# A change to a kernel

A Trainium2 kernel in raw Bass. Each change is traced through the code before it is run; then its result is given, and at the end why.

## The inputs

From the reference program:

~~~python
D_MODEL = 1024
BATCH = 1
SEQ = 1024
DEPTH = 2
CHUNK = 64
Q_BLOCK = 128
HEAD_DIM = 64
ROT_DIM = HEAD_DIM // 4
ROPE_THETA = 500000.0
EPS = 1e-6
N_FOX_HEADS = 8
N_DSA_HEADS = 8
N_IDX_HEADS = 8
IDX_DIM = 64
TOPK_MAX = 256
FOX_W = N_FOX_HEADS * HEAD_DIM
DSA_W = N_DSA_HEADS * HEAD_DIM
EVEN_SIZES = (FOX_W, FOX_W, FOX_W, N_FOX_HEADS,
              DSA_W, HEAD_DIM, HEAD_DIM,
              N_IDX_HEADS * IDX_DIM, IDX_DIM, N_IDX_HEADS)
EVEN_IN = FOX_W * 3 + N_FOX_HEADS + DSA_W + 2 * HEAD_DIM + N_IDX_HEADS * IDX_DIM + IDX_DIM + N_IDX_HEADS
EVEN_MIX = FOX_W + DSA_W
N_SWA_HEADS = 16
N_SWA_KV = 2
WINDOW = 128
WINDOW_CHUNKS = WINDOW // CHUNK
ODD_SIZES = (N_SWA_HEADS * HEAD_DIM, N_SWA_KV * HEAD_DIM, N_SWA_KV * HEAD_DIM)
ODD_IN = N_SWA_HEADS * HEAD_DIM + 2 * N_SWA_KV * HEAD_DIM
ODD_MIX = N_SWA_HEADS * HEAD_DIM
D_FF = 2816
CONV_W = 3
N_EVEN = (DEPTH + 1) // 2
N_ODD = DEPTH // 2
kernel_name = 'hybrid_fox_dsa_swa_convffn'
F32 = jnp.float32
def setup_inputs(seed: int = 0) -> dict:
    key = jax.random.key(seed)
    ks = jax.random.split(key, 16)
    n = jax.random.normal
    x = n(ks[0], (BATCH, SEQ, D_MODEL), F32)
    positions = (jax.random.randint(ks[1], (BATCH, 1), 0, 4096)
                 + jnp.arange(SEQ)[None, :]).astype(jnp.int32)
    norm_gains = 1.0 + 0.05 * n(ks[2], (DEPTH, 4, D_MODEL), F32)
    even_w_in = n(ks[3], (N_EVEN, D_MODEL, EVEN_IN), F32) * D_MODEL ** -0.5
    even_b_forget = 3.0 + 0.5 * n(ks[4], (N_EVEN, N_FOX_HEADS), F32)
    even_w_out = n(ks[5], (N_EVEN, EVEN_MIX, D_MODEL), F32) * EVEN_MIX ** -0.5
    odd_w_qkv = n(ks[6], (N_ODD, D_MODEL, ODD_IN), F32) * D_MODEL ** -0.5
    odd_sinks = 0.5 * n(ks[7], (N_ODD, N_SWA_HEADS), F32)
    odd_w_out = n(ks[8], (N_ODD, ODD_MIX, D_MODEL), F32) * ODD_MIX ** -0.5
    ffn_w_in = n(ks[9], (DEPTH, D_MODEL, 2 * D_FF), F32) * D_MODEL ** -0.5
    ffn_conv_w = n(ks[10], (DEPTH, CONV_W, 2 * D_FF), F32) * CONV_W ** -0.5
    ffn_conv_b = 0.01 * n(ks[11], (DEPTH, 2 * D_FF), F32)
    ffn_w_out = n(ks[12], (DEPTH, D_FF, D_MODEL), F32) * D_FF ** -0.5
    return {'x': x, 'positions': positions, 'norm_gains': norm_gains,
            'even_w_in': even_w_in, 'even_b_forget': even_b_forget, 'even_w_out': even_w_out,
            'odd_w_qkv': odd_w_qkv, 'odd_sinks': odd_sinks, 'odd_w_out': odd_w_out,
            'ffn_w_in': ffn_w_in, 'ffn_conv_w': ffn_conv_w, 'ffn_conv_b': ffn_conv_b,
            'ffn_w_out': ffn_w_out}
def setup_inputs(seed=0):
    import zlib
    import numpy as np
    out = dict(_drawn_inputs(seed))
    spreads = {}
    factors = {'odd_sinks': 8.0, 'ffn_conv_b': 4.343}
    for name, (base, spread) in spreads.items():
        noise = np.random.default_rng([zlib.crc32(name.encode()), seed]).standard_normal(out[name].shape)
        drawn = base * np.exp(spread * noise) if base else spread * noise
        out[name] = __import__('jax').numpy.asarray(drawn.astype(out[name].dtype))
    for name, factor in factors.items():
        out[name] = (out[name] * factor).astype(out[name].dtype)
    return out
~~~

## The kernel

This version passes the check below. Parts that the changes do not touch are left out, as marked.

~~~python
from contextlib import ExitStack
from itertools import accumulate
import numpy as np
import concourse.bass as bass
from concourse import mybir
F32 = mybir.dt.float32
F32R = mybir.dt.float32r
BF16 = mybir.dt.bfloat16
I32 = mybir.dt.int32
U32 = mybir.dt.uint32
ALU = mybir.AluOpType
ACT = mybir.ActivationFunctionType
AX = mybir.AxisListType
P = 128
T = 1024
D = 1024
KT = D // P
TB = T // P
HALF = 512
HD = 64
CHUNK = 64
# ... lines 22 to 25 left out
NH = 8
# ... lines 27 to 33 left out
K_ID, K_TRI, K_SWA, K_DSA1, K_CHUNK = 0, 128, 256, 512, 640
K_FREQ, K_EPS, K_ONE, K_NROW, K_BIT, K_END = 768, 769, 770, 771, 780, 812
def constants():
# ... lines 37 to 42 left out
    kk = np.arange(2 * P)[None, :] // CHUNK - 2
# ... lines 44 to 56 left out
class Stage:
    used = []
    def __init__(self, nc, name):
        self.nc, self.name, self.ctx = nc, name, ExitStack()
    def __enter__(self):
        return self
    def __exit__(self, *a):
        return self.ctx.__exit__(*a)
    def sb(self, name, shape, dt=F32, side="left"):
        return self.ctx.enter_context(self.nc.sbuf_tensor(f"{self.name}_{name}", shape, dt, side=side))
    def ps(self, name, shape):
        return self.ctx.enter_context(self.nc.psum_tensor(f"{self.name}_{name}", shape, F32))
    def sem(self, name):
        Stage.used.append(self.nc.alloc_semaphore(f"{self.name}_{name}"))
        return Stage.used[-1]
    @staticmethod
    def recycle(nc):
        nc.clear_and_free_semaphores(Stage.used)
        nc.all_engine_barrier()
        Stage.used = []
class Halves:
    def __init__(self, hi, lo):
        self.hi, self.lo = hi, lo
# ... lines 80 to 88 left out
def halves(r):
    return slice(HD * r, HD * r + HD), slice(HD * (1 - r), HD * (1 - r) + HD)
# ... lines 91 to 99 left out
def swap_halves(sp, dst, src, landed):
    for base in (0, HD):
        for r in range(2):
            to, of = base + ROT // 2 * r, base + ROT // 2 * (1 - r)
            sp.dma_start(dst[to:to + ROT // 2, :], src[of:of + ROT // 2, :]).then_inc(landed, 16)
def in_order(text):
    return [(w.rstrip("0123456789"), int(w[len(w.rstrip("0123456789")):])) for w in text.split()]
LAST_STEPS = in_order(
    "step0 corner0 step1 corner1 first0 step2 mix0 first1 step3 add0 step4 corner2 second0 step5 mix1 first2 step6 scale0 step7 add1 "
# ... lines 109 to 116 stand in the diff
    FV_AT = (2, 3, 0, 1)
    EARLY = 2
    def __init__(self, st, w):
        self.raw = [st.sb(f"raw{s}", [P, KT, P], side="right") for s in range(2)]
        self.w_hi, self.w_lo = st.sb("w_hi", [P, 4, KT, P], F32R, side="right"), st.sb("w_lo", [P, 4, KT, P], F32R, side="right")
        self.prod = [st.ps(f"prod{s}", [P, T]) for s in range(2)]
# ... lines 123 to 126 left out
    def pieces(self, n):
        if n == self.N_KEY:
            return [(C_IK, HD, 0), (C_DK, HD, HD)]
        if n == self.N_MISC:
            return [(C_FLOG, 32, 0), (C_IW - 24, 32, 32), (C_DV, HD, HD)]
# ... lines 132 to 139 left out
        for c, width, to in self.pieces(n):
# ... lines 141 to 151 left out
    def first_half(self, pe, n, k, act):
        out = self.prod[n][:, 0:HALF]
# ... lines 154 to 156 left out
def setup_stage(nc, block, g, x, positions, norm_gains, conv_w, conv_b, b_forget, consts, gain, act, fw):
    with Stage(nc, "setup") as st:
# ... lines 159 to 161 left out
        grow = st.sb("grow", [P, D])
# ... lines 163 to 167 left out
        ps = [st.ps(f"ps{i}", [P, KT, P]) for i in range(2)]
        pt = fw.prod[1][:, HALF:T]
        const_in, x_in, small_in, pos_in = st.sem("const_in"), [st.sem(f"x_in{b}") for b in range(TB)], st.sem("small_in"), st.sem("pos_in")
        gain_in = st.sem("gain_in")
# ... lines 172 to 177 left out
        def _(sp):
            xv = x[0].rearrange("(b p) d -> p b d", p=P)
            for b in range(TB):
                sp.dma_start(xin[:, b, :], xv[:, b, :]).then_inc(x_in[b], 16)
                if b == 0:
                    sp.dma_start(g.const[:], consts).then_inc(const_in, 16)
# ... lines 184 to 196 left out
            sp.wait_ge(turns_out, 48)
            sp.wait_ge(plain, 2)
            for r in (0, ROT // 2, HD, HD + ROT // 2):
                sp.dma_start(g.sin[r:r + ROT // 2, :], g.turn_dram[0 if r % HD else 2]).then_inc(fw.turns_in, 16)
# ... lines 201 to 211 stand in the diff
            def root(b):
                sc.wait_ge(x_in[b], 16)
                if b:
                    sc.wait_ge(sq_done, b)
                sc.activation(junk[:], xin[:, b, :], ACT.Square, accum_out=ss[:, b:b + 1]).then_inc(sq_done, 1)
                sc.wait_ge(sq_done, b + 1)
                sc.activation(std[:, b:b + 1], ss[:, b:b + 1], ACT.Sqrt, bias=g.const[:, K_EPS:K_EPS + 1],
                              scale=1.0 / D).then_inc(std_done, 1)
            sc.wait_ge(const_in, 16)
            sc.activation(warm[:], g.const[:, K_ONE:K_ONE + 1], ACT.Sqrt)
# ... lines 222 to 237 left out
        def _(pe):
            pe.wait_ge(const_in, 16)
            ident = g.const[:, K_ID:K_ID + P]
            for b in range(TB):
# ... lines 242 to 244 left out
                for k in range(KT):
                    mm = pe.transpose(ps[b % 2][:, k, :], h[:, b % 2, k * P:(k + 1) * P], ident)
# ... lines 247 to 260 left out
        def _(dve):
            steps = [0]
            def link(ins):
                steps[0] += 1
                ins.then_inc(ang_step, 1)
                dve.wait_ge(ang_step, steps[0])
# ... lines 267 to 291 left out
            dve.wait_ge(gain_in, 16)
# ... lines 293 to 321 left out
def even_front_stage(nc, block, g, fw, act, fqk, dq, fv, kk, dv, iw, isc, packs, select, rounds, pre, heads):
    N_KEY, N_MISC, N_IQ, N_FQK, N_DQ, N_FV = fw.N_KEY, fw.N_MISC, fw.N_IQ, fw.N_FQK, fw.N_DQ, fw.N_FV
    ROPED = [N_KEY] + [N_IQ + i for i in range(4)] + [N_DQ + i for i in range(4)]
    BLOCKS = range(2, TB)
    NB = len(BLOCKS)
    steps = [(h, b) for h in range(NH) for b in BLOCKS]
# ... lines 328 to 344 left out
    with Stage(nc, "front") as st:
# ... lines 346 to 376 left out
        def _(sp):
# ... lines 378 to 401 left out
            sp.dma_start(pre.negc[0][:], g.negc_dram[0:1, :].partition_broadcast(P)).then_inc(pre_bias, 16)
        @block.scalar
        def _(sc):
            def hi(n):
                fw.hi(sc, n)
            def take(n):
# ... lines 408 to 410 left out
                if n == N_FQK + 1:
                    sc.wait_ge(summed, len(steps))
                if n == N_FQK + 2:
                    sc.wait_ge(dots_done, len(steps))
                if n == N_FQK + 4:
                    sc.wait_ge(stored, 16)
                if n == N_FQK + 6:
                    sc.wait_ge(summed, len(steps))
# ... lines 419 to 436 left out
            for r in range(2):
                sc.activation(k_hi[HD * r:HD * r + HD, :], kk[0:HD, :], ACT.Copy).then_inc(key_hi, 1)
# ... lines 439 to 444 left out
            sc.activation(forget, forget, ACT.Ln, bias=g.const[0:NH, K_ONE:K_ONE + 1]).then_inc(forget_exp, 1)
# ... lines 446 to 457 left out
            def pre_pack(b):
# ... lines 459 to 461 left out
                if b < 2:
                    pack_hi(sc, pre.q[h], heads[h][0], h % 2).then_inc(pre_hi, 1)
                elif b == 2:
                    sc.activation(pre.mask_id[:], ident, ACT.Copy).then_inc(pre_hi, 1)
                    sc.activation(pre.mask[:], g.const[:, K_TRI:K_TRI + P], ACT.Copy).then_inc(pre_hi, 1)
                elif b <= 6:
                    own, other = halves(h % 2)
                    if b < 6:
                        sc.activation(pre.k_hi[h][own if b % 2 else other, :], heads[h][2][own, :], ACT.Copy).then_inc(pre_hi, 1)
# ... lines 471 to 480 left out
            for b in range(TB):
                sc.wait_ge(ones_set, b + 2)
                sc.wait_ge(fv_done, b + 1)
                sc.activation(fv[:, b, :, 0:HD], fv_ps(b).rearrange("p (h d) -> p h d", h=NH), ACT.Copy).then_inc(fv_taken, 1)
# ... lines 485 to 492 left out
        def _(pool):
            pool.wait_ge(fw.act_ready, TB)
            pool.memset(rot_in_fqk, 0.0).then_inc(cleared, 1)
            pool.memset(dv[:, :, HD:VW], 1.0).then_inc(ones_set, 1)
            for n in [*range(2, BY_DVE[0]), *range(BY_DVE[-1] + 1, fw.N_ALL)]:
# ... lines 498 to 500 left out
                if n == N_DQ:
                    pool.wait_ge(dots_done, len(steps))
                    pool.memset(rot_in_fv, 0.0).then_inc(cleared, 1)
            def set_ones(b):
                pool.wait_ge(rope_done, ROPED.index(N_DQ) + 1 + min(3, (NH * VW * (b + 1) - 1) // T))
                pool.memset(fv[:, b, :, HD:VW], 1.0).then_inc(ones_set, 1)
            def pre_query(h, r):
                pool.wait_ge(pre_hi, h + 1)
                pool.wait_ge(select.minus_ready, r + 1)
                pack_lo(pool, pre.q[h], heads[h][0], h % 2).then_inc(pre_lo, 1)
            def pre_keys(h, i, r):
                own = halves(h % 2)[0]
                pool.wait_ge(pre_hi, 2 * h + 5)
                pool.wait_ge(select.minus_ready, r + 1)
# ... lines 515 to 615 left out
        def _(dve):
# ... lines 617 to 633 left out
            def take_misc():
                v = bank("turn", N_MISC)[:].rearrange("p (b c) -> p b c", b=TB)
                dve.wait_ge(misc_turned, 1)
                dve.tensor_copy(dv[:, :, 0:HD], v[:, :, HD:P]).then_inc(misc_taken, 1)
                dve.tensor_scalar(iw[:], v[:, :, HD - NH:HD], float(NH ** -0.5), None, ALU.mult).then_inc(misc_taken, 1)
# ... lines 639 to 666 left out
            for r in range(2):
                dve.wait_ge(key_hi, r + 1)
                dve.tensor_tensor(k_lo[HD * r:HD * r + HD, :], kk[0:HD, :], k_hi[0:HD, :].bitcast(F32), ALU.subtract).then_inc(key_lo, 1)
# ... lines 670 to 691 left out
            dve.wait_ge(summed, len(steps))
# ... lines 693 to 703 left out
    pre.hi_done, pre.lo_done, pre.bias_in, pre.fv_done, pre.fv_taken = pre_hi, pre_lo, pre_bias, fv_done, fv_taken
FIRST_ROPED = 13
SIGNS_BY_TILE = (0, 2, 4, 6, 8, 10, 12, 14, 16, 18, 20)
EARLY_ROUNDS = 26
KB = 1024
class OddFront:
# ... lines 710 to 712 left out
    PAIRS, ROWS = 4, 8
# ... lines 714 to 719 left out
    def __init__(self, nc, g, st, base, act, new_act, w, sinks, early, w_mix, mix_rows, x_src, x_mid, gains, ps, stats, x_in, x_out, gain_in,
# ... lines 721 to 723 left out
        self.x_src, self.x_mid, self.gains, self.ps = x_src, x_mid, gains, ps
        self.x_in, self.x_out, self.gain_in = x_in, x_out, gain_in
# ... lines 726 to 767 left out
        self.S, self.TR = ([ps[i][:, HALF * h:HALF * h + HALF] for h in range(2)] for i in (0, 1))
        self.O, self.U, self.Y = ps[2][:, 0:HALF], ps[2][:, HALF:T], ps[3]
# ... lines 770 to 777 left out
        self.T_ready, self.copied, self.O_ready, self.den_ready, self.inv_ready, self.O_taken = (
            st.sem(x) for x in ("T_ready", "copied", "O_ready", "den_ready", "inv_ready", "O_taken"))
# ... lines 780 to 821 left out
    def sync(self, sp, load_up):
# ... lines 823 to 832 left out
        for n in range(self.EARLY, self.N_ALL):
# ... lines 834 to 837 left out
            if n == self.EARLY + 1:
                sp.dma_start(self.sink[:].rearrange("p i s -> p (i s)"), self.sinks.partition_broadcast(P)).then_inc(self.sink_in, 16)
# ... lines 840 to 842 left out
        for k in range(KT):
            for i, r in enumerate(self.mix_rows(k)):
                sp.dma_start(self.mraw[k][HD * i:HD * i + HD, :], self.w_mix[r:r + HD, :]).then_inc(self.m_in[k], 16)
        sp.wait_ge(self.q_lo, 32)
        sp.wait_ge(self.v_turned, 2)
        sp.dma_start(self.g1[:], self.gains[0].partition_broadcast(P)).then_inc(self.gain_in, 16)
        sp.dma_start(self.g2[:], self.gains[1].partition_broadcast(P)).then_inc(self.gain_in, 16)
# ... lines 850 to 860 left out
    def scalar(self, sc, split_w):
# ... lines 862 to 873 left out
        def pack_keys():
            sc.wait_ge(self.rope_done, 1)
            for kv in range(2):
                for r in range(2):
                    sc.activation(self.k_hi[kv][HD * r:HD * r + HD, :], self.dest(N_KEY)[HD * kv:HD * kv + HD, :], ACT.Copy).then_inc(self.key_hi, 1)
# ... lines 879 to 893 left out
        def copy(n):
# ... lines 895 to 898 left out
            sc.activation(self.pT[n % 2][0:nk].rearrange("p a b -> p (a b)"), self.TR[n % 2][0:nk, :], ACT.Copy).then_inc(self.copied, 1)
# ... lines 900 to 979 left out
    def gpsimd(self, pool):
# ... lines 981 to 986 left out
        pool.memset(self.v_even[:, :, :, HD:VW], 1.0).then_inc(self.ones_set, 1)
        pool.memset(self.v_odd[:, :, :, HD:VW], 1.0).then_inc(self.ones_set, 1)
# ... lines 989 to 1013 left out
    def tensor(self, pe):
# ... lines 1015 to 1066 left out
        def values(n):
# ... lines 1068 to 1073 left out
            if n >= 1:
                pe.wait_ge(self.O_taken, n)
# ... lines 1076 to 1105 left out
    def turn_parts(self, pe, n):
        ident = self.g.const[:, K_ID:K_ID + P]
        for kind, i in self.slot_uses(n):
# ... lines 1109 to 1115 left out
            if kind == "o":
                pe.wait_ge(self.O_taken, 4 * b + 2 * half + 2)
# ... lines 1118 to 1127 left out
    def vector(self, dve, up_lo):
# ... lines 1129 to 1164 left out
        def normalise(n):
# ... lines 1166 to 1170 left out
            dve.tensor_tensor(one(self.den), sums[:, :, HD:VW], one(self.es), ALU.add).then_inc(self.den_ready, 1)
# ... lines 1172 to 1176 left out
            dve.tensor_tensor(self.o[:, c % 2, 4 * kv:4 * kv + 4, :], sums[:, :, 0:HD], one(self.inv).to_broadcast([P, self.PAIRS, HD]),
                              ALU.mult).then_inc(self.O_taken, 1)
# ... lines 1179 to 1189 left out
        def first(b):
            if b == 0:
                dve.wait_ge(self.gain_in, 32)
# ... lines 1193 to 1228 left out
        for i, v in enumerate((self.v_even, self.v_odd)):
            blocks = TB - i
            dve.wait_ge(self.v_turned, i + 1)
            dve.tensor_copy(v[:, :, :, 0:HD], self.aux[i][:, 0:blocks * P].rearrange("p (b h d) -> p b h d", b=blocks, h=2)).then_inc(self.v_taken, 1)
# ... lines 1233 to 1256 left out
class Selection:
    ROUNDS = 31
    ORDER = (7, 2, 6, 3, 5, 4)
    BLOCKS = range(2, TB)
# ... lines 1261 to 1399 left out
    def late_chores(self, rounds):
        return 7 * rounds + 8 + self.nb + 1 + 6 * self.nb
    def chore_work(self, i, rounds):
        if i < 7 * rounds:
            k = i % 7
            return 200 + WIDTH[self.ORDER[k]] if k < 6 else 750
        i -= 7 * rounds
# ... lines 1407 to 1413 left out
    def late_chore(self, dve, i, rounds):
        r, k = divmod(i, 7)
        if r < rounds:
            if k < 6:
                self.count_candidate(dve, self.ORDER[k])
            else:
                self.decide(dve, self.ROUNDS - rounds + r, self.need)
        elif i < 7 * rounds + 8:
            self.next_number(dve, i - 7 * rounds)
        elif i <= 7 * rounds + 8 + self.nb:
            self.restore(dve, i - 7 * rounds - 8)
        else:
            b, k = divmod(i - 7 * rounds - 9 - self.nb, 6)
            self.finish(dve, b + 2, k)
class EarlyHeads:
    def __init__(self, nc, k_at, q_at, bias_at):
        def at(nm, shape, dt, offset):
            return nc.alloc_sbuf_tensor_at(f"pre_{nm}", shape, dt, offset=offset)
        self.k_hi = [at(f"k_hi{i}", [P, T], F32R, k_at + 4 * KB * i) for i in range(2)]
        self.k_lo = [at(f"k_lo{i}", [P, T], F32R, k_at + 4 * KB * (2 + i)) for i in range(2)]
        self.q = [at(f"q{i}", [P, T], F32R, q_at + 4 * KB * i) for i in range(2)]
        self.negc = [at(f"negc{i}", [P, T], F32, bias_at + 4 * KB * i) for i in range(2)]
        self.mask_id, self.mask = (at(x, [P, P], F32R, bias_at + 8 * KB + 4 * P * i) for i, x in enumerate(("mask_id", "mask")))
        self.q_at, self.q_end = q_at, q_at + 8 * KB
        self.bias_at = bias_at
def causal_stage(nc, block, g, heads, dsa_keys, spare, steps, select, rounds, pre):
    parts = [(n, c, min(x["nk"], c + HALF)) for n, x in enumerate(steps) for c in range(0, x["nk"], HALF)]
    N, NPARTS = len(steps), len(parts)
    first = [next(j for j, p in enumerate(parts) if p[0] == n) for n in range(N)]
    last = [j - 1 for j in first[1:]] + [NPARTS - 1]
    RING, TURNS, AHEAD, EXP_AHEAD, NP, ROWS, GRP = 4, 2, 6, 4, 6, 8, 4
    BEHIND, PT = 2, 4
    HEADS = len(heads)
    FOX_PARTS = first[TB * NH]
    KEYS_AFTER = 4
    fox = lambda n: steps[n]["h"] < NH
    by_dve = [not fox(n) and c > 0 for n, c, e in parts]
    dve_upto = [sum(by_dve[:j + 1]) for j in range(NPARTS)]
    with Stage(nc, "mix") as st:
        TR = [st.ps(f"TR{s}", [P, HALF]) for s in range(TURNS)]
        O = [st.ps(f"O{s}", [P, 512]) for s in range(2)]
        S = [st.ps(f"S{s}", [P, HALF]) for s in range(RING)]
        prob = st.sb("prob", [P, NP, T])
        pT = st.sb("probT", [P, PT, HALF])
        low = st.sb("low", [P, ROWS, 2])
        rs = st.sb("rs", [P, ROWS])
        st.sb("q_room", [P, (pre.q_end - nc.sbuf_base) // 4])
        q, k_hi, k_lo, negc, mask_id, mask = pre.q, list(pre.k_hi), list(pre.k_lo), pre.negc, pre.mask_id, pre.mask
        k_hi.append(st.sb("k_hi2", [P, T], F32R))
        assert nc.sbuf_base <= pre.bias_at
        k_lo.append(nc.alloc_sbuf_tensor_at("mix_k_lo2", [P, T], F32R, offset=spare[0]))
        select.rank, select.eq = (nc.alloc_sbuf_tensor_at(f"mix_{x}", [P, T], F32, offset=at) for x, at in zip(("rank", "eq"), spare[1:]))
        S_ready, S_taken, exp_done, T_ready = (st.sem(x) for x in ("S_ready", "S_taken", "exp_done", "T_ready"))
        copied_act, copied_dve, summed, rs_ready, O_taken = (st.sem(x) for x in ("copied_act", "copied_dve", "summed", "rs_ready", "O_taken"))
# ... lines 1468 to 1471 left out
        chores = select.late_chores(rounds)
        CHORE_PARTS = first[TB * NH + TB - 1]
        spare_time = list(accumulate(4 * (e - c) + 20 if j >= AHEAD + BEHIND else 0 for j, (n, c, e) in enumerate(parts[:CHORE_PARTS])))
        work = [0] + list(accumulate(select.chore_work(i, rounds) for i in range(chores)))
        due = [sum(w * spare_time[-1] < work[-1] * t for w in work[:-1]) for t in spare_time]
        for b in range(2, TB):
            at = first[TB * NH + b] - 1
            due[at] = max(due[at], chores - 6 * (TB - 1 - b))
        due = list(accumulate(due, max))
        def key_slot(h):
            return h % 2 if h < NH else 2
        def bias(n, c, e):
            return negc[steps[n]["h"] % 2][:, c:e] if fox(n) else steps[n]["bias"][:, c:e]
        def pack_head_hi(act, h, what):
            x, r, k = heads[h]
# ... lines 1487 to 1495 left out
        def pack_sparse_keys(act, r):
            act.activation(k_hi[2][HD * r:HD * r + HD, :], dsa_keys, ACT.Copy).then_inc(key_hi, 1)
        def pack_head_lo(engine, h):
            x, r, k = heads[h]
            if h >= 3:
                engine.wait_ge(lo_packed, h - 2)
            if h < NH:
# ... lines 1503 to 1516 left out
        for h in range(2, HEADS):
            begin = first[TB * (h - 1)] - AHEAD + 1
            for i, what in enumerate(("own", "other", "query") if h < NH else ("query",)):
# ... lines 1520 to 1529 left out
        def _(sp):
            sp.wait_ge(pre.fv_done, TB)
            for h in range(1, NH):
                if h >= 2:
                    sp.wait_ge(S_taken, last[TB * (h - 1) - 1] + 1)
                sp.dma_start(negc[h % 2][:], g.negc_dram[h:h + 1, :].partition_broadcast(P)).then_inc(negc_in[h % 2], 16)
        @block.gpsimd
        def _(pool):
            own, other = halves(1)
            pool.wait_ge(pre.lo_done, 5)
            pool.wait_ge(first_other, 1)
            for c in range(0, T, T // 4):
                w = slice(c, c + T // 4)
                lo = pool.tensor_tensor(k_lo[1][other, w], heads[1][2][own, w], k_hi[1][own, w].bitcast(F32), ALU.subtract)
            lo.then_inc(first_other, 1)
            for h in range(2, HEADS):
                pack_head_lo(pool, h)
                if h == KEYS_AFTER:
                    pool.wait_ge(key_hi, 2)
                    for r in range(2):
                        pool.tensor_tensor(k_lo[2][HD * r:HD * r + HD, :], dsa_keys, k_hi[2][HD:P, :].bitcast(F32), ALU.subtract).then_inc(key_lo, 1)
            pool.wait_ge(lo_packed, HEADS - 2)
        @block.tensor
        def _(pe):
            def scores(j):
                n, c, e = parts[j]
                h, b, ks = steps[n]["h"], steps[n]["b"], key_slot(steps[n]["h"])
                if j == first[TB * h] and h < 2:
                    pe.wait_ge(pre.hi_done, h + 6)
                    pe.wait_ge(pre.lo_done, h + 4)
# ... lines 1560 to 1565 left out
                if j >= RING:
                    pe.wait_ge(S_taken, j - RING + 1)
                out, queries = S[j % RING][:, 0:e - c], q[h % 2][:, b * P:(b + 1) * P]
                pe.matmul(out, queries, k_hi[ks][:, c:e], start=True, stop=False)
                if fox(n) and e == steps[n]["nk"]:
                    pe.matmul(S[j % RING][:, e - c - P:e - c], mask_id[:], mask[:], start=False, stop=False)
                pe.matmul(out, queries, k_lo[ks][:, c:e], start=False, stop=True).then_inc(S_ready, 1)
            def turn(j):
                n, c, e = parts[j]
                pe.wait_ge(exp_done, n + 1)
                if j >= TURNS:
                    wait_copied(pe, j - TURNS)
                for k in range(c, e, P):
                    mm = pe.transpose(TR[j % TURNS][:, k - c:k - c + P], prob[:, n % NP, k:k + P], g.const[:, K_ID:K_ID + P])
                mm.then_inc(T_ready, 1)
            def values(j):
                n, c, e = parts[j]
                grp, i = divmod(n, GRP)
                wait_copied(pe, j)
                if i == 0 and c == 0 and grp >= 2:
                    pe.wait_ge(O_taken, grp - 1)
                for k in range(c, e, P):
                    mm = pe.matmul(O[grp % 2][:, i * VW:(i + 1) * VW], pT[:, j % PT, k - c:k - c + P], steps[n]["v"](k // P),
                                   start=k == 0, stop=k + P == steps[n]["nk"])
# ... lines 1590 to 1592 left out
            pe.wait_ge(pre.fv_taken, TB)
            for j in range(NPARTS + BEHIND):
                if j + AHEAD < NPARTS:
                    scores(j + AHEAD)
                if j < NPARTS:
# ... lines 1598 to 1603 stand in the diff
                nk = steps[n]["nk"]
                act.wait_ge(S_taken, last[n] + 1)
                act.activation(prob[:, n % NP, 0:nk], prob[:, n % NP, 0:nk], ACT.Exp,
                               bias=low[:, n % ROWS, last[n] - first[n]:last[n] - first[n] + 1], scale=-1.0).then_inc(exp_done, 1)
            def copy(j):
# ... lines 1609 to 1612 left out
                act.activation(pT[:, j % PT, 0:e - c], TR[j % TURNS][:, 0:e - c], ACT.Copy).then_inc(copied_act, 1)
            done = 0
            for j in range(NPARTS):
                if j == 2:
                    own, other = halves(1)
                    act.activation(k_hi[1][other, :], heads[1][2][own, :], ACT.Copy).then_inc(first_other, 1)
# ... lines 1619 to 1630 left out
        def _(dve):
            def bias_max(j):
# ... lines 1633 to 1637 left out
                if fox(n) and n % TB == 0 and n:
                    dve.wait_ge(negc_in[steps[n]["h"] % 2], 16 * ((steps[n]["h"] + 1) // 2))
                if i:
                    dve.wait_ge(S_taken, j)
                elif TB * NH + 2 <= n < TB * NH + TB:
                    select.settle(dve)
                dve.tensor_tensor_reduce(prob[:, n % NP, c:e], S[j % RING][:, 0:e - c], bias(n, c, e), -0.125,
                                         low[:, n % ROWS, i - 1:i] if i else BIG, ALU.add, ALU.min,
                                         low[:, n % ROWS, i:i + 1]).then_inc(S_taken, 1)
            def copy(j):
# ... lines 1648 to 1651 left out
                dve.tensor_copy(pT[:, j % PT, 0:e - c], TR[j % TURNS][:, 0:e - c]).then_inc(copied_dve, 1)
            def normalise(grp):
                x, r = steps[grp * GRP], grp * GRP % ROWS
                dve.wait_ge(summed, last[grp * GRP + GRP - 1] + 1)
                sums = O[grp % 2][:, 0:GRP * VW].rearrange("p (s c) -> p s c", c=VW)
                inv = rs[:, r:r + GRP].rearrange("p (s c) -> p s c", c=1)
                dve.reciprocal(inv, sums[:, :, HD:HD + 1]).then_inc(rs_ready, 1)
                dve.wait_ge(rs_ready, grp + 1)
                dve.tensor_tensor(x["o"][:, x["b"]:x["b"] + GRP, x["col"]:x["col"] + HD], sums[:, :, 0:HD],
                                  inv.to_broadcast([P, GRP, HD]), ALU.mult).then_inc(O_taken, 1)
            dve.wait_ge(pre.bias_in, 16)
            groups = chore = 0
            for j in range(NPARTS + AHEAD + BEHIND + 1):
                if j < NPARTS:
# ... lines 1666 to 1674 left out
            dve.wait_ge(O_taken, N // GRP)
# ... lines 1676 to 1680 left out
def trunk_stage(nc, g, name, layer, act, w_mix, mix_rows, w_in, w_out, gains, x_src, x_mid, x_dst, onward, ps, odd_mixer=None, ahead=None, heads=None):
# ... lines 1682 to 1684 left out
    NP = 7 * NS
    A11, S2, S1, S3, A12, S4, A22 = range(7)
    DT = FT // 2
# ... lines 1688 to 1700 left out
    if odd_mixer:
        G, SMALL, RING, Y, RAW = base, base + 90 * KB, base + 90 * KB + 512, base + 114 * KB + 512, base + 122 * KB + 512
        odd_input, act = act, act_halves(nc, "odd_act", base + 130 * KB + 512)
    else:
        RING, RAW, Y, G = base, base + 24 * KB, base + 32 * KB, base + 40 * KB
        SMALL = base + 128 * KB
# ... lines 1707 to 1752 left out
    s4_lo, s4_hi = (at(f"s4_{x}", [P, DT, HALF], F32R, G + a * KB) for a, x in ((0, "lo"), (44, "hi")))
    wt = at("wt", [P, DT, HALF], F32, R)
    c2 = at("c2", [P, TB // 2, D], F32, R + 32 * KB)
    c11 = at("c11", [P, TB // 2, HALF], F32, Y)
# ... lines 1757 to 1763 left out
    H = [slice(h * HALF, (h + 1) * HALF) for h in range(2)]
# ... lines 1765 to 1770 left out
    ident = g.const[:, K_ID:K_ID + P]
    with Stage(nc, name) as st:
        st.sb("arena", [P, (194 * KB + 512 if odd_mixer else 129 * KB) // 4])
        raw_in = [st.sem(f"raw_in{i}") for i in range(2 if odd_mixer else 4)]
        gain_in = [st.sem(f"gain_in{i}") for i in range(2)]
# ... lines 1776 to 1804 left out
        odd = odd_mixer and OddFront(nc, g, st, base, odd_input, act, *odd_mixer, w_mix, mix_rows, x_src, x_mid, gains, ps,
                                     ([ss1, ss2], [std1, std2], [inv1, inv2]), x_in, x_out, gain_in[0],
                                     sq1, iv1, sq2, iv2, mixed, summed, h_ready)
        FIRST_STEPS = in_order("heads0 heads1 mix0 mix1 heads2 heads3 mix2 heads4 heads5 mix3 heads6 heads7 mix4 mix5 mix6 mix7")
        heads_bank = lambda b: ps[2 + b % 2].rearrange("p (k c) -> p k c", k=KT)
        last_in = lambda n, ring: n + (NP - 1 - n) // ring * ring
        slot_free = lambda u: last_in(2 + u, NW) + 1
        MIXES = 0 if odd else TB
        if ahead:
            next_in, next_hi, next_lo = [st.sem(f"next_in{i}") for i in range(2)], st.sem("next_hi"), st.sem("next_lo")
# ... lines 1815 to 1821 stand in the diff
        def out_bank(p, b):
            return ps_bank(out_bank_index(p, b))
        def turn_bank(i):
            return ps_bank(TURN_AT[i])
        def wait_turn_bank(eng, i):
# ... lines 1827 to 1857 left out
        for q in range(-1, steps_of(P3)):
            early = {P7: "t3", P6: "t2", P4: "t4", P5: "t1"}.get((q + 1) // DT)
            late = {P1: "s3", P7: "s2", P6: "s1", P4: "s4"}.get(q // DT)
            for kind, j in ((early, (q + 1) % DT), (late, q % DT)):
# ... lines 1862 to 1884 left out
        with nc.Block() as block:
            @block.sync
            def _(sp):
                def load_gains(i, norm, first, second):
                    sp.dma_start(norm.g1[:], first.partition_broadcast(P)).then_inc(gain_in[i], 16)
                    if second is not None:
                        sp.dma_start(norm.g2[:], second.partition_broadcast(P)).then_inc(gain_in[i], 16)
# ... lines 1892 to 1900 left out
                def load_up(u):
                    if u >= 2:
                        sp.wait_ge(up_lo, u - 1)
                    elif odd:
                        sp.wait_ge(odd.O_taken, odd.NG)
# ... lines 1906 to 2018 left out
                for n in range(TB + 4, 2 * TB):
                    for i in range(2 if ahead and n == TB + 4 else 0):
                        w, columns = ahead
                        sp.wait_ge(step_done, steps_of(P3) + WHOLE)
                        sp.dma_start(next_raw[i][:], w.rearrange("(k p) c -> p k c", p=P)[:, :, columns[i]:columns[i] + P]).then_inc(next_in[i], 16)
                    load_x(n)
            @block.scalar
            def _(sc):
# ... lines 2027 to 2238 left out
                for what, b in LAST_STEPS:
# ... lines 2240 to 2249 left out
                    elif what == "next" and ahead:
                        sc.wait_ge(next_in[b], 16)
                        sc.wait_ge(step_done, steps_of(P3) + WHOLE)
                        sc.activation(next_w[0][b][:], next_raw[b][:], ACT.Copy).then_inc(next_hi, 1)
# ... lines 2254 to 2256 left out
            def _(pool):
# ... lines 2258 to 2284 left out
                for q in range(BY_POOL):
                    pool.wait_ge(a_hi, q + 1)
                    pool.tensor_tensor(a_slot(q)[1], a_source(q), a_slot(q)[0].bitcast(F32), ALU.subtract).then_inc(a_lo, 1)
                    pool.wait_ge(b_hi, q + 1)
# ... lines 2289 to 2295 stand in the diff
                    pe.wait_ge(h_ready, n + 1)
                    for k in range(KT):
                        mm = pe.transpose(dst[:, k * P:(k + 1) * P], n_mid.h[n % 2][:, k * P:(k + 1) * P], ident)
                    mm.then_inc(turned, 1)
                def up_half(u, h, between=None):
                    for k in range(KT):
                        if between is not None and k == KT // 2:
                            between()
                        mm = three_passes(pe, [ps[u % 4][:, H[h]]], whi[u % 3][:, k, :], wlo[u % 3][:, k, :],
                                          [act.hi[h][:, k, :]], [act.lo[h][:, k, :]], k == 0, k == KT - 1)
                    return mm
                def up_tile(u):
# ... lines 2308 to 2314 left out
                    for k in range(KT):
                        mm = three_passes(pe, [ps[u % 4][:, h] for h in H], whi[u % 3][:, k, :], wlo[u % 3][:, k, :],
# ... lines 2317 to 2371 left out
                            pe.wait_ge(o11_done, i + 1)
                        for k in range(4):
                            c = (4 * (i % 2) + k) * P
                            mm = pe.transpose(turn_bank(i)[:, k * P:(k + 1) * P], out_h_of(b)[:, c:c + P], ident)
                        mm.then_inc(out_turned, 1)
# ... lines 2377 to 2383 stand in the diff
                def mix_block(b, ks):
                    for k in ks:
                        if b == 0:
                            pe.wait_ge(mlo_done, k + 1)
                        mm = three_passes(pe, [ps[b % 2][:, h] for h in H], act.block(act.hi, b)[:, k, :], act.block(act.lo, b)[:, k, :],
                                          [mhi[:, k, h] for h in H], [mlo[:, k, h] for h in H], k == 0, k == KT - 1)
                    return mm
                def mix_blocks():
# ... lines 2392 to 2401 left out
                    for b in range(2, TB):
# ... lines 2403 to 2405 left out
                        if b == 2:
                            pe.wait_ge(o_lo, TB)
                            turn(0, ps[2])
                        if b == 3:
                            turn(1, ps[3])
                        if b >= 3:
                            pe.wait_ge(lo_done, b - 2)
                            turn(b - 1, ps[2 + (b - 1) % 2])
# ... lines 2414 to 2419 left out
                    turn(TB - 1, ps[2 + (TB - 1) % 2])
# ... lines 2421 to 2424 left out
                if odd:
# ... lines 2426 to 2435 left out
                    pe.wait_ge(odd.O_taken, odd.NG)
# ... lines 2437 to 2460 left out
                for i in range(2 if ahead else 0):
                    pe.wait_ge(next_lo, i + 1)
# ... lines 2463 to 2475 left out
            def _(dve):
                def mix(n, src):
                    if n == 0:
                        dve.wait_ge(gain_in[0], 32)
# ... lines 2480 to 2635 left out
                def out_mix(b):
                    n = TB + b
                    if b == 0:
                        dve.wait_ge(gain_in[1], 32 if onward else 16)
# ... lines 2640 to 2762 left out
    return next_w if ahead else None
def build(nc, x, positions, norm_gains, even_w_in, even_b_forget, even_w_out, odd_w_qkv, odd_sinks, odd_w_out,
# ... lines 2765 to 2767 left out
    Stage.used = []
    g = G()
    with Stage(nc, "main") as st:
        g.const = st.sb("const", [P, K_END])
# ... lines 2772 to 2774 left out
        g.bf = st.sb("bf", [NH, 16])
        g.negc_dram = nc.dram_tensor("negc_dram", [NH, T], F32).ap()
# ... lines 2777 to 2780 left out
        const, TRI, CH = g.const, K_TRI, K_CHUNK
        row = lambda l, n: norm_gains[l, n:n + 1, :]
        def halves_of(scope, side):
            return Halves(*([scope.sb(f"{p}{h}", [P, KT, HALF], F32R, side=side) for h in range(2)] for p in ("hi", "lo")))
        o = Stage(nc, "o")
        bias = Stage(nc, "sel")
        isc = bias.sb("isc", [P, PACK[-1] + WIDTH[-1]], side="right")
        select = Selection(bias, g, isc)
        eh = Stage(nc, "e_h")
        act = halves_of(eh, "right")
        act_at = nc.sbuf_top
        wring = Stage(nc, "wring")
        fw = FrontWeights(wring, even_w_in[0])
        with nc.Block() as block:
            setup_stage(nc, block, g, x, positions, norm_gains, ffn_conv_w, ffn_conv_b, even_b_forget, consts, row(0, 0), act, fw)
            with Stage(nc, "even") as ev:
                fv_at = -(-nc.sbuf_base // 32) * 32
                fv = ev.sb("fv", [P, TB, NH, VW])
                fqk_at = -(-nc.sbuf_base // 32) * 32
                fqk = ev.sb("fqk", [P, 8, T])
                dq = ev.sb("dq", [P, 4, T])
                kk = ev.sb("kk", [P, T])
                dv = ev.sb("dv", [P, TB, VW])
                iw = ev.sb("iw", [P, TB, NH])
                pack_at = [fv_at + 4096 * i for i in range(4)] + [fqk_at + 4096 * i for i in (2, 3)]
                k_hi, k_lo, *qp = [nc.alloc_sbuf_tensor_at(f"even_{nm}", [P, T], F32R, offset=at)
                                   for nm, at in zip(("ik_hi", "ik_lo", "q0", "q1", "q2", "q3"), pack_at)]
                early = EARLY_ROUNDS
                heads = [(fqk[:, h // 2, :], h % 2, fqk[:, 4 + h // 2, :]) for h in range(NH)]
                heads += [(dq[:, h // 2, :], h % 2, None) for h in range(NH)]
                pre = EarlyHeads(nc, act_at + 48 * KB, act_at - 8 * KB, act_at + 16 * KB)
                even_front_stage(nc, block, g, fw, act, fqk, dq, fv, kk, dv, iw, isc, (qp, k_hi, k_lo), select, early, pre, heads)
                wring.__exit__(None, None, None)
                eh.__exit__(None, None, None)
                o_dsa, o_fox = (o.sb(x, [P, TB, D // 2], side="right") for x in ("o_dsa", "o_fox"))
                dsa_bias = lambda b: (const[:, K_CHUNK:K_CHUNK + P] if b == 0 else const[:, K_DSA1:K_DSA1 + 2 * P] if b == 1
                                      else isc[:, packed(b)])
                steps = [dict(h=h, b=b, nk=(b + 1) * P, col=h * HD, o=o_fox, v=lambda kt, h=h: fv[:, kt, h, :])
                         for h in range(NH) for b in range(TB)]
                steps += [dict(h=NH + h, b=b, nk=(b + 1) * P, col=h * HD, o=o_dsa, v=lambda kt: dv[:, kt, :], bias=dsa_bias(b))
                          for h in range(NH) for b in range(TB)]
                causal_stage(nc, block, g, heads, kk[HD:P, :], [fqk_at + 4 * KB * i for i in (1, 0, 4)], steps, select, select.ROUNDS - early, pre)
        with Stage(nc, "rest") as rs:
            act = act_halves(nc, "rest", -(-nc.sbuf_base // 32) * 32)
            rs.sb("act", [P, 16 * KT * P])
            o.__exit__(None, None, None)
            bias.__exit__(None, None, None)
            Stage.recycle(nc)
            trunk_ps = Stage(nc, "trunk")
            ps = [trunk_ps.ps(f"ps{i}", [P, T]) for i in range(4)]
            early = trunk_stage(nc, g, "l0", 0, act, even_w_out[0], lambda k: [P * k], ffn_w_in, ffn_w_out, (row(0, 1), row(0, 2), row(0, 3), row(1, 0)),
                        x[0], x_mid, x_odd, True, ps, ahead=(odd_w_qkv[0], OddFront.COLUMN), heads=(o_fox, o_dsa))
            Stage.recycle(nc)
        trunk_stage(nc, g, "l1", 1, act, odd_w_out[0], lambda k: [HD * (4 * (k // 2) + k % 2), HD * (4 * (k // 2) + 2 + k % 2)], ffn_w_in, ffn_w_out, (row(1, 1), row(1, 2), row(1, 3), None),
                        x_odd, x_mid, out[0], False, ps, odd_mixer=(odd_w_qkv[0], odd_sinks, early))
        trunk_ps.__exit__(None, None, None)
_INS = ['x', 'positions', 'norm_gains', 'even_w_in', 'even_b_forget', 'even_w_out', 'odd_w_qkv', 'odd_sinks',
        'odd_w_out', 'ffn_w_in', 'ffn_conv_w', 'ffn_conv_b', 'ffn_w_out']
# ... lines 2839 to 2848 left out
~~~

## The check

Each version is built for the chip and then run in the instruction-level simulator with its race detector on. The run must end, and the outputs must be finite and agree with the reference within bounds. A version can fail by a data race, a semaphore race, a deadlock, NaN or inf, wrong values, a read of memory that it has not written, or a refusal by the build. The simulator fills memory that was never written with NaN and refuses most reads of bytes that still belong to an earlier tile.

## Change 1, to the kernel above

~~~diff
--- before.py
+++ after.py
@@ -109,8 +109,8 @@
     "step8 corner3 second1 step9 mix2 first3 step10 scale1 "
     "step11 left0 left1 step12 left2 add2 square0 square1 step13 left3 second2 mix3 square2 step14 add3 step15 square3 second3 scale2 bias0 "
     "step16 step17 step18 scale3 step19 step20 step21 "
-    "split0 first4 mix4 split1 next0 add4 second4 scale4 first5 mix5 split2 next1 add5 second5 scale5 first6 mix6 split3 add6 second6 scale6 "
-    "first7 mix7 split4 add7 second7 scale7 split5 split6 split7")
+    "split0 first4 mix4 split1 next0 add4 first5 mix5 split2 second4 scale4 next1 add5 first6 mix6 split3 second5 scale5 add6 "
+    "first7 split4 second6 mix7 scale6 add7 split5 second7 scale7 split6 split7")
 class FrontWeights:
     N_KEY, N_MISC, N_IQ, N_FQK, N_DQ, N_FV = 0, 1, 2, 6, 14, 18
     N_ALL = N_FV + 4
@@ -201,11 +201,11 @@
                 sp.dma_start(g.cos[r:r + ROT // 2, :], g.turn_dram[1]).then_inc(fw.turns_in, 16)
         @block.scalar
         def _(sc):
+            sc.dma_start(grow[:], gain.partition_broadcast(P)).then_inc(gain_in, 16)
             sc.dma_start(freq[:], consts[:, K_FREQ:K_FREQ + 2]).then_inc(pos_in, 16)
             chunks = positions.rearrange("a (c q) -> (a c) q", q=P // 2)
             for f in range(ROT // 2):
                 sc.dma_start(pos_i[ROT * f:ROT * f + ROT, :], chunks).then_inc(pos_in, 16)
-            sc.dma_start(grow[:], gain.partition_broadcast(P)).then_inc(gain_in, 16)
             def hi(b):
                 sc.wait_ge(turned, b + 1)
                 sc.activation(act.block(act.hi, b), ps[b % 2][:], ACT.Copy).then_inc(hi_done, 1)
@@ -1598,6 +1598,11 @@
                     turn(j)
                 if j >= BEHIND:
                     values(j - BEHIND)
+            pe.wait_ge(S_taken, NPARTS)
+            pe.wait_ge(O_taken, TB * NH // GRP)
+            for b in range(2):
+                for k in range(HALF // P):
+                    pe.transpose(S[2 * b][:, k * P:(k + 1) * P], steps[0]["o"][:, b, k * P:(k + 1) * P], g.const[:, K_ID:K_ID + P])
         @block.scalar
         def _(act):
             def exp(n):
@@ -1815,7 +1820,7 @@
             next_raw = [at(f"next_raw{i}", [P, KT, P], F32, unit(2 + i)) for i in range(2)]
             next_w = [[at(f"next_{part}{i}", [P, KT, P], F32R, unit(u + j)) for i, u in enumerate((0, 4))] for j, part in enumerate(("hi", "lo"))]
         Y_AT, X_AT = (5, 6, 7, 0), (2, 1, 3, 4)
-        TURN_IN = [(0, 2), (0, 7), (1, 5)]
+        TURN_IN = [(0, 2), (1, 1), (1, 6)]
         TURN_AT = [5, 6, 7, 0] + [5, 6, 7] * 4
         def ps_bank(i):
             return ps[i // 2][:, H[i % 2]]
@@ -2289,7 +2294,9 @@
                     pool.tensor_tensor(b_slot(q)[1], b_source(q), b_slot(q)[0].bitcast(F32), ALU.subtract).then_inc(b_lo, 1)
                 for i in range(2 if ahead else 0):
                     pool.wait_ge(next_hi, i + 1)
-                    pool.tensor_tensor(next_w[1][i][:], next_raw[i][:], next_w[0][i][:].bitcast(F32), ALU.subtract).then_inc(next_lo, 1)
+                    for k in range(0, KT, 2):
+                        lo = pool.tensor_tensor(next_w[1][i][:, k:k + 2], next_raw[i][:, k:k + 2], next_w[0][i][:, k:k + 2].bitcast(F32), ALU.subtract)
+                    lo.then_inc(next_lo, 1)
             @block.tensor
             def _(pe):
                 def turn(n, dst):
@@ -2377,7 +2384,7 @@
                 def turn_heads(b):
                     if b >= 2:
                         pe.wait_ge(o_lo, b - 1)
-                    for k in range(KT):
+                    for k in range(HALF // P if b < 2 else 0, KT):
                         part, c = heads[k * P // HALF], k * P % HALF
                         mm = pe.transpose(heads_bank(b)[:, k, :], part[:, b, c:c + P], ident)
                     mm.then_inc(o_turned, 1)
~~~

### Trace

1. The hunks in order.
- `LAST_STEPS`: the tail is reordered; `secondN` and `scaleN` move later for blocks 4 to 7, and `split4`, `split5` shift.
- `setup_stage` scalar queue: the `grow` DMA (`gain_in`) moves ahead of the `freq` and `pos_i` DMAs (`pos_in`).
- `causal_stage` tensor block: two waits (`S_taken`, `O_taken`), then 8 transposes from `o_fox` into `S[0]` and `S[2]`, with no increment.
- `TURN_IN`: `(0, 7), (1, 5)` become `(1, 1), (1, 6)`.
- Trunk GpSimd: the `next_w[1][i]` subtract is split into four ops over `k:k + 2`, with `next_lo` on the last.
- `turn_heads`: for `b < 2`, `k` runs 4..7 instead of 0..7.

2. What the last hunk now needs. `heads_bank(b)` is `ps[2 + b % 2]` viewed as `[P, 8, 128]`, and `heads=(o_fox, o_dsa)`. For `k` = 0..3, `k * P // HALF` = 0, so those transposes turned `o_fox`. For `b` = 0 and 1 they are gone. Columns 0:512 of `ps[2]` and `ps[3]` must therefore already hold the turned `o_fox` blocks, written in the previous stage under the names `S[0]` and `S[2]`.

3. Do the banks coincide? A `[P, T]` fp32 tensor takes 4 KiB per partition, which is two banks. The four trunk tensors `ps0..ps3` fill all eight banks.
- With allocation rising from bank 0, `ps[2]` is banks 4-5 and `ps[3]` is banks 6-7.
- In `causal_stage`, `TR` takes two `[P, 512]` banks (0, 1), `O` takes two (2, 3), and `S` takes four (4, 5, 6, 7).
- So `S[0]` is bank 4, the first half of `ps[2]`, and `S[2]` is bank 6, the first half of `ps[3]`.
- This assumes `fw.prod` is released first, which `wring.__exit__` does before `causal_stage`; eight banks leave no room otherwise.
- With allocation from the top down, `S[0]` would be the second half of `ps[2]`, and the layout would be wrong too.

Under the rising order the addresses agree.

4. The source of the new transposes. `steps[0]["o"]` is `o_fox`, `[P, TB, 512]` in SBUF; the slices `[:, b, k*128:(k+1)*128]` for `k` 0..3 stay within it. It is written by `normalise` on VectorE, which ends in `.then_inc(O_taken, 1)`. The fox steps number `TB * NH` = 64, so they form 16 groups of `GRP` = 4. `pe.wait_ge(O_taken, TB * NH // GRP)` waits for 16. Only VectorE increments `O_taken`, one per group, so 16 covers groups 0..15. Blocks 0 and 1 of head h belong to group 2h, at most 14. The total reaches `N // GRP` = 32, so the wait can be met. This read is ordered.

5. The destination. Blocks have `nk` = 128..1024. Blocks 0..3 give one part each and blocks 4..7 give two, so each head has 12 parts and `NPARTS` = 16 × 12 = 192. `bias_max(j)` reads `S[j % RING]` and increments `S_taken` once per part. The last reads of `S[0]` and `S[2]` are at j = 188 and 190. `pe.wait_ge(S_taken, NPARTS)` waits for 192 and covers both. The scores matmuls into those banks finished before those reads.

The remaining VectorE work reads `O` (banks 2, 3) and `TR` (banks 0, 1), so no bank is shared. An fp32 transpose from SBUF into an F32 PSUM tensor, with the identity as operand, is legal. Four packed into one bank accumulate nothing. Within the stage this closes.

6. Who writes those bytes under the name that reads them? After the block ends, `Stage(nc, "mix")` has released `mix_S0` and `mix_S2`. `Stage.recycle(nc)` then runs `all_engine_barrier`, and `trunk_ps.ps(f"ps{i}", [P, T])` creates new tensors `trunk_ps0..3`. `FIRST_STEPS` begins `heads0 heads1 mix0`.
- For `b` = 0, `turn_heads` writes `heads_bank(0)[:, 4:8, :]`, columns 512:1024 of `trunk_ps2`, then increments `o_turned`.
- For `b` = 1 it does the same on `trunk_ps3`.
- Columns 0:512 of both receive no write under the trunk names from these two `turn_heads` calls.
- `mix_block` writes `ps[b % 2]`, that is `ps[0]` and `ps[1]`, not these.
- `turn(0, ps[2])` comes only at `b == 2` of `mix_blocks`, after `pe.wait_ge(o_lo, TB)`, which is after the heads have been consumed.

The consumer that waits on `o_turned` is left out and the diff does not touch it. Its need is fixed by `mix_block`, which runs over all `KT` slices `act.block(act.hi, b)[:, k, :]`, so slices 0..3 of `heads_bank(0)` must be evacuated. The first access to columns 0:512 of `trunk_ps2` is therefore a read, and the last writer of those bytes was `mix_S0`. The check states that the simulator refuses most reads of bytes that still belong to an earlier tile. This read is of that kind, on every schedule, at `heads0` of layer 0.

7. Is the unsignalled write also a race? The eight transposes carry no `then_inc`. The Trainium skill, on the TensorE page, states that matmuls complete in program order and that a transpose is a matmul. The later `o_turned` increment on the trunk's `k` = 7 transpose thus lands after them, and the barrier lies between as well. The timing is sound; ownership of the bytes is what fails.

8. The setup DMA. `grow` keeps its own semaphore, and `dve.wait_ge(gain_in, 16)` still waits for the full count. `pos_in` still receives the same number of increments. Only the issue order changes, and no wait depended on it.

9. The GpSimd split. `k` = 0, 2, 4, 6 cover slices 0..7 of `[P, KT, P]`, and the four writes are disjoint. The Trainium skill, on the GPSIMD page, warns that consecutive Pool instructions are not a barrier between Q7 cores. Here each core handles its own 16 partitions in all four ops, and that page describes a core starting instruction N+1 after its share of N. Completion of the last op needs all eight cores. `pe.wait_ge(next_lo, i + 1)` still sees one increment per `i`. Whether the detector credits the first three writes to the last increment is possible grounds for a report, but this comes at the end of layer 0.

10. `LAST_STEPS` and `TURN_IN`. The new tail still holds `split0..7`, `first`, `mix`, `add`, `second` and `scale` 4..7, and `next0`, `next1`, each once. Per block the order first, mix, add, second, scale holds: block 6 runs `first6 mix6 add6 second6 scale6`, and block 7 likewise. The bodies and slot waits of these steps, and the use of `TURN_IN`, are left out, so buffer reuse and deadlock there cannot be settled. Both act in the FFN tail, after the heads.

11. Weighing.
- Steps 4, 5, 7 and 8 close, and no new operand is illegal.
- Step 6 is certain if the ownership rule covers these PSUM tensors, and it is met at the start of the layer 0 trunk.
- Steps 9 and 10 are only possible faults and come later.
- A pass would need the simulator to let the aliased PSUM bytes carry over between names.

The forecast is a refused read of `trunk_ps2` columns 0:512, which still hold `mix_S0` data.

Verdict before the run: it reads memory that it has not written, or goes out of bounds (chance of passing: 17 in 100).

### Result

The version read memory that it had not written, or went out of bounds.

~~~text
RuntimeError: Attempt to read data for psum tensor trunk_ps2 (id: 17) accessed memory that's potentially conflicting with
  - mix_S0 (line 68, 
~~~

## Trying a fix

Step 6 found this fault: the refused `trunk_ps2` is `ps[2]`, and `mix_S0` is `S[0]`, the conflicting tensor; the message is cut after line 68. The early transposes need the reader's tensor name. Allocating the trunk banks before `causal_stage` supplies it, including `S[2]` within `trunk_ps3`.

~~~diff
--- before.py
+++ after.py
@@ -1437,5 +1437,5 @@
         self.q_at, self.q_end = q_at, q_at + 8 * KB
         self.bias_at = bias_at
-def causal_stage(nc, block, g, heads, dsa_keys, spare, steps, select, rounds, pre):
+def causal_stage(nc, block, g, heads, dsa_keys, spare, steps, select, rounds, pre, ps):
     parts = [(n, c, min(x["nk"], c + HALF)) for n, x in enumerate(steps) for c in range(0, x["nk"], HALF)]
     N, NPARTS = len(steps), len(parts)
@@ -1451,7 +1451,7 @@
     dve_upto = [sum(by_dve[:j + 1]) for j in range(NPARTS)]
     with Stage(nc, "mix") as st:
-        TR = [st.ps(f"TR{s}", [P, HALF]) for s in range(TURNS)]
-        O = [st.ps(f"O{s}", [P, 512]) for s in range(2)]
-        S = [st.ps(f"S{s}", [P, HALF]) for s in range(RING)]
+        TR = [ps[0][:, HALF * s:HALF * s + HALF] for s in range(TURNS)]
+        O = [ps[1][:, HALF * s:HALF * s + HALF] for s in range(2)]
+        S = [ps[2 + s // 2][:, HALF * (s % 2):HALF * (s % 2) + HALF] for s in range(RING)]
         prob = st.sb("prob", [P, NP, T])
         pT = st.sb("probT", [P, PT, HALF])
@@ -2820,4 +2820,6 @@
                 wring.__exit__(None, None, None)
                 eh.__exit__(None, None, None)
+                trunk_ps = Stage(nc, "trunk")
+                ps = [trunk_ps.ps(f"ps{i}", [P, T]) for i in range(4)]
                 o_dsa, o_fox = (o.sb(x, [P, TB, D // 2], side="right") for x in ("o_dsa", "o_fox"))
                 dsa_bias = lambda b: (const[:, K_CHUNK:K_CHUNK + P] if b == 0 else const[:, K_DSA1:K_DSA1 + 2 * P] if b == 1
@@ -2827,5 +2829,5 @@
                 steps += [dict(h=NH + h, b=b, nk=(b + 1) * P, col=h * HD, o=o_dsa, v=lambda kt: dv[:, kt, :], bias=dsa_bias(b))
                           for h in range(NH) for b in range(TB)]
-                causal_stage(nc, block, g, heads, kk[HD:P, :], [fqk_at + 4 * KB * i for i in (1, 0, 4)], steps, select, select.ROUNDS - early, pre)
+                causal_stage(nc, block, g, heads, kk[HD:P, :], [fqk_at + 4 * KB * i for i in (1, 0, 4)], steps, select, select.ROUNDS - early, pre, ps)
         with Stage(nc, "rest") as rs:
             act = act_halves(nc, "rest", -(-nc.sbuf_base // 32) * 32)
@@ -2834,6 +2836,4 @@
             bias.__exit__(None, None, None)
             Stage.recycle(nc)
-            trunk_ps = Stage(nc, "trunk")
-            ps = [trunk_ps.ps(f"ps{i}", [P, T]) for i in range(4)]
             early = trunk_stage(nc, g, "l0", 0, act, even_w_out[0], lambda k: [P * k], ffn_w_in, ffn_w_out, (row(0, 1), row(0, 2), row(0, 3), row(1, 0)),
                         x[0], x_mid, x_odd, True, ps, ahead=(odd_w_qkv[0], OddFront.COLUMN), heads=(o_fox, o_dsa))
~~~

The early transposes now write columns 0:512 of `trunk_ps2` and `trunk_ps3`, the tensors `heads_bank` reads. Four tensors of two banks replace eight single banks, so the total stays eight and each view lies in one bank. The second layer already slices such halves. The remaining risk is a fault in the reordered `LAST_STEPS` or `TURN_IN`, whose bodies are left out, that the early stop hid. A pass is more likely than not. Chance of passing: 77 in 100.

The patched version passed the check.

The run confirms that one set of trunk tensors across both stages ends the refusal; the patched version was not run on a chip. If step 3's rising allocation holds, the addresses are as before: the patch only quiets the check, while the code now fixes the overlap that allocation order gave. It gives up no part of the change, and `S[2]` was mended alike. No run tested the other hunks alone.

## Why change 1 failed

The rule comes from the check's statement: most reads are refused when the bytes still belong to an earlier tensor. Ownership follows the tensor through which the bytes were written, so an equal address is not enough.

Before the change, `for k in range(KT)` in `turn_heads` wrote all eight slices of `heads_bank(b)` through the trunk tensor, which protected the later read.

Likely only the checker objects. The Trainium skill's PSUM page says that nothing resets PSUM data within a process. That serves the read if the two allocations coincide as inferred; not run on a chip.

The trace in hindsight. Step 6 decided it and holds.

Step 3 assumed rising allocation. The two tensors that the message pairs likely confirm it, since top-down order would leave columns 0:512 of `ps[2]` over `S[1]`. Step 6 inferred the reader from left-out lines, and the message does not name the reading instruction. Step 8's claim about issue order and step 10's placing of `TURN_IN` also rested on left-out lines.

The result settles step 11's doubt: the ownership rule covers PSUM tensors. The patched version keeps the GpSimd split of step 9, the reorderings of step 10 and the unsignalled transposes of step 7, so the simulator accepts them together; that does not prove them on a chip.

To carry over. When a change moves a PSUM write into an earlier stage and drops it from the later one, check that the later read goes through the same tensor that was written, still allocated, and not a new tensor at the same address.
